# A change to a kernel

A Trainium2 kernel in raw Bass. Each change is traced through the code before it is run; then its result is given, and at the end why.

## The inputs

From the reference program:

~~~python
D_MODEL = 1024
BATCH = 1
SEQ = 512
DEPTH = 2
D_MIX = D_MODEL
D_CONV = D_MIX // 2
CONV_WIDTH = 31
CONV_PAD = CONV_WIDTH // 2
HEAD_DIM = 64
N_Q_HEADS = (D_MIX - D_CONV) // HEAD_DIM
N_KV_HEADS = 2
GQA_GROUP = N_Q_HEADS // N_KV_HEADS
D_ATTN = N_Q_HEADS * HEAD_DIM
D_KV = N_KV_HEADS * HEAD_DIM
D_IN = 2 * D_CONV + D_ATTN + 2 * D_KV
WINDOW = 128
BLOCK = 128
D_FF = 2816
EPS = 1e-6
kernel_name = "hybrid_conformer_conv_swa_alibi_macaron"
_drawn_inputs = setup_inputs
def setup_inputs(seed: int = 0) -> dict:
    key = jax.random.key(seed)
    ks = jax.random.split(key, 24)
    f32 = jnp.float32
    def nrm(k, shape, scale):
        return jax.random.normal(k, shape, f32) * scale
    def gain(k, shape):
        return 1.0 + 0.02 * jax.random.normal(k, shape, f32)
    return {
        "x": jax.random.normal(ks[0], (BATCH, SEQ, D_MODEL), f32),
        "ffn1_norm": gain(ks[1], (DEPTH, D_MODEL)),
        "ffn1_w_gate": nrm(ks[2], (DEPTH, D_MODEL, D_FF), D_MODEL ** -0.5),
        "ffn1_w_up": nrm(ks[3], (DEPTH, D_MODEL, D_FF), D_MODEL ** -0.5),
        "ffn1_w_down": nrm(ks[4], (DEPTH, D_FF, D_MODEL), D_FF ** -0.5),
        "mix_norm": gain(ks[5], (DEPTH, D_MODEL)),
        "w_in": nrm(ks[6], (DEPTH, D_MODEL, D_IN), D_MODEL ** -0.5),
        "conv_w": nrm(ks[7], (DEPTH, CONV_WIDTH, D_CONV), CONV_WIDTH ** -0.5),
        "conv_b": nrm(ks[8], (DEPTH, D_CONV), 0.01),
        "conv_ln_g": gain(ks[9], (DEPTH, D_CONV)),
        "conv_ln_b": nrm(ks[10], (DEPTH, D_CONV), 0.01),
        "attn_sink": nrm(ks[11], (DEPTH, N_Q_HEADS), 0.5),
        "out_norm_conv": gain(ks[12], (DEPTH, D_CONV)),
        "out_norm_attn": gain(ks[13], (DEPTH, D_ATTN)),
        "w_out": nrm(ks[14], (DEPTH, D_MIX, D_MODEL), D_MIX ** -0.5),
        "ffn2_norm": gain(ks[15], (DEPTH, D_MODEL)),
        "ffn2_w_gate": nrm(ks[16], (DEPTH, D_MODEL, D_FF), D_MODEL ** -0.5),
        "ffn2_w_up": nrm(ks[17], (DEPTH, D_MODEL, D_FF), D_MODEL ** -0.5),
        "ffn2_w_down": nrm(ks[18], (DEPTH, D_FF, D_MODEL), D_FF ** -0.5),
        "final_norm": gain(ks[19], (D_MODEL,)),
    }
def setup_inputs(seed=0):
    import zlib
    import numpy as np
    out = dict(_drawn_inputs(seed))
    spreads = {}
    factors = {'ffn1_norm': 4.496,
     'conv_b': 3.895,
     'conv_ln_g': 12.707,
     'conv_ln_b': 27.69,
     'out_norm_conv': 18.704,
     'out_norm_attn': 16.702,
     'ffn2_norm': 7.03,
     'final_norm': 8.002}
    for name, (base, spread) in spreads.items():
        noise = np.random.default_rng([zlib.crc32(name.encode()), seed]).standard_normal(out[name].shape)
        drawn = base * np.exp(spread * noise) if base else spread * noise
        out[name] = __import__('jax').numpy.asarray(drawn.astype(out[name].dtype))
    for name, factor in factors.items():
        out[name] = (out[name] * factor).astype(out[name].dtype)
    return out
~~~

## The kernel

This version passes the check below. Parts that the changes do not touch are left out, as marked.

~~~python
import math
from contextlib import ExitStack
import numpy as np
import concourse.bass as bass
from concourse import mybir
P = 128
D_MODEL, SEQ, DEPTH, D_FF = 1024, 512, 2, 2816
D_CONV, CONV_WIDTH, HEAD_DIM = 512, 31, 64
N_Q_HEADS, N_KV_HEADS = 8, 2
GROUP = N_Q_HEADS // N_KV_HEADS
CONV_PAD = CONV_WIDTH // 2
EPS = 1e-6
MASKED = 1e30
ND = D_MODEL // P
NF = D_FF // P
NC = D_CONV // P
NB = SEQ // P
RING = 4
LINE = 64
BANKS = 4
# ... lines 21 to 41 left out
CONV_W = 24
CONV_B = CONV_W + NC * CONV_WIDTH
LN_G, LN_B, G_CONV, G_ATTN = CONV_B + 4, CONV_B + 8, CONV_B + 12, CONV_B + 16
SINK = CONV_B + 20
N_PAR = SINK + N_Q_HEADS
# ... lines 47 to 51 left out
def keys_of(b):
    first = max(0, b - 1)
# ... lines 54 to 80 left out
            for k in range(len(ATT))]
ATT_BANK[ATT["spread", NB - 1, 0]] = 6
TURNS = list(ATT)
ATT_BEFORE = [next((TURNS[j] for j in range(k - 1, -1, -1) if ATT_BANK[j] == ATT_BANK[k]), None)
# ... lines 85 to 101 stand in the diff
        def sb(name, shape, dt=F32, stack=ctx, align=32):
            return stack.enter_context(nc.sbuf_tensor(name, shape, dt, align_bytes=align))
        def sem(name):
            return ctx.enter_context(nc.semaphore(name))
# ... lines 106 to 112 left out
        par = sb("par", [P, N_PAR])
# ... lines 114 to 122 left out
        x = sb("x", [P, ND, SEQ], align=LINE)
        xs_hi = sb("xs_hi", [P, ND, SEQ], F32R)
        xs_lo = sb("xs_lo", [P, ND, SEQ], F32R)
        stage = sb("stage", [P, RING, 8 * P])
        w_hi = sb("w_hi", [P, RING, 8 * P], F32R)
        w_lo = sb("w_lo", [P, RING, 8 * P], F32R)
        work = sb("work", [P, BANKS, SEQ])
        sq = sb("sq", [P, SEQ])
        sq_sum = sb("sq_sum", [P, SEQ])
# ... lines 132 to 142 left out
        with ExitStack() as region:
# ... lines 144 to 153 left out
            glu = sb("glu", [P, NC, SEQ + 2 * CONV_PAD], F32, region)
# ... lines 155 to 161 left out
        LN_BANK = [6, 3, 6, 2]
# ... lines 163 to 169 left out
        bank = [ctx.enter_context(nc.psum_tensor(f"bank{i}", [P, SEQ], F32)) for i in range(8)]
        side_bank = bank[7]
        conv_bank = [bank[2], bank[3]]
        landed = [sem(f"landed{i}") for i in range(RING)]
# ... lines 174 to 188 left out
        x_summed = sem("x_summed")
        x_kept = sem("x_kept")
# ... lines 191 to 198 left out
        squared = sem("squared")
        sq_added = sem("sq_added")
# ... lines 201 to 208 left out
        padded = sem("padded")
        scaled = sem("scaled")
        out_scaled = sem("out_scaled")
        x_copied = sem("x_copied")
# ... lines 213 to 218 stand in the diff
        qk_hi = sem("qk_hi")
        v_turned = sem("v_turned")
        v_made = sem("v_made")
        scored = sem("scored")
# ... lines 223 to 262 left out
        def prep_no(l, which):
            return l * 3 + which
# ... lines 265 to 277 left out
        V_SLOT = BANKS - 1
        block = ctx.enter_context(nc.Block())
        @block.sync
        def _(sp):
# ... lines 282 to 284 left out
            def ffn_loads(l, which, base):
# ... lines 286 to 289 left out
                if which == 0:
                    sp.wait_ge(x_split, prep_no(l, 0) * ND + ND)
                    sp.dma_start(par[:], params[bass.ds(l, 1)].rearrange("o p n -> p (o n)")).then_inc(par_landed, 16)
                with sp.Fori(0, ND) as m:
                    at = 0
# ... lines 295 to 318 left out
        def _(pool):
# ... lines 320 to 335 left out
            def add_square(prep, m, first=False, of=sq):
                pool.wait_ge(squared, prep * ND + m + 1)
                if not first:
                    pool.wait_ge(sq_added, prep * ND + m)
                start = zero[:, 0:1].to_broadcast([P, SEQ])
                nc.gpsimd.tensor_tensor(sq_sum[:], start if first else sq_sum[:], of[:],
                                        ALU.add).then_inc(sq_added, 1)
            def ffn_steps(l, base, next_prep, last):
                with pool.Fori(0, NF // 2) as i:
                    for j in range(4):
                        low(l, base + i * 4 + j + RING, j)
                at = base + 2 * NF
                for j in range(4):
                    low(l, at + RING + j, j)
                add_square(next_prep, 0, first=True)
                with pool.Fori(1, ND - 1) as m:
                    for j in range(4):
                        low(l, at + m * 4 + RING + j, j)
                    add_square(next_prep, m)
# ... lines 355 to 361 stand in the diff
            pool.wait_ge(first_low, 1)
            pool.sem_inc(split, 1)
            pool.wait_ge(x_split, ND)
# ... lines 365 to 372 stand in the diff
                def add_products(first, count):
                    for n in range(first, first + count):
                        c, t = divmod(n, P_TAPS)
                        if t == 0:
                            continue
                        add = n - c - 1
                        if t > 1:
                            pool.wait_ge(tap_added, l * NC * (P_TAPS - 1) + add)
                        pool.wait_ge(tap_product, l * NC * P_TAPS + n + 1)
                        nc.gpsimd.tensor_tensor(y_conv[:, c, :], y_conv[:, c, :], product[add % 3][:],
                                                ALU.add).then_inc(tap_added, 1)
                def sink_args(b):
                    pool.wait_ge(scores_taken, l * N_UNITS + (b + 1) * 2 * GROUP)
                    nc.gpsimd.tensor_tensor(sink_arg[:, 2 * b:2 * b + 2, :].rearrange("p g c -> p (g c)"),
                                            neg_max[:, 2 * b:2 * b + 2, :].rearrange("p g c -> p (g c)"),
                                            par[:, SINK:SINK + N_Q_HEADS], ALU.add).then_inc(sink_ready, 1)
                def denominators(b):
                    pool.wait_ge(sink_exped, l * NB + b + 1)
                    pool.wait_ge(exped, l * N_UNITS + (b + 1) * 2 * GROUP)
                    nc.gpsimd.tensor_tensor(den[:, 2 * b:2 * b + 2, :].rearrange("p g c -> p (g c)"),
                                            p_sum[:, 2 * b:2 * b + 2, :].rearrange("p g c -> p (g c)"),
                                            sink_exp[:, 2 * b:2 * b + 2, :].rearrange("p g c -> p (g c)"),
                                            ALU.add).then_inc(den_made, 1)
                def add_channel(c):
                    pool.wait_ge(taps_merged, l * NC + c + 1)
                    if c > 1:
                        pool.wait_ge(channels_added, l * (NC - 1) + c - 1)
                    nc.gpsimd.tensor_tensor(channel_sum[:], y_conv[:, 0, :] if c == 1 else channel_sum[:],
                                            y_conv[:, c, :], ALU.add).then_inc(channels_added, 1)
                done = 0
                for t in range(12):
                    mix_low(t)
                    add_products(done, P_SPREAD[t])
                    done += P_SPREAD[t]
                add_products(done, P_SPREAD[12])
                done += P_SPREAD[12]
                add_products(done, P_SPREAD[13])
                done += P_SPREAD[13]
                sink_args(0)
                for g in range(N_GROUPS):
# ... lines 413 to 415 left out
                        denominators(DEN_IN.index(g))
                    late = sum(u // GROUP == g for u in LATE_PRODUCTS)
                    add_products(done, late)
# ... lines 419 to 425 stand in the diff
                    if g >= 4:
                        mix_low(12 + g - 4)
                for s in range(4):
                    low(l, MIX_S + 16 + s + RING, s % RING)
                    for m in (2 * s, 2 * s + 1):
                        pool.wait_ge(evicted, turn_no(l, MIX_T + OUT_A_TURN + m) + 1 + BANKS)
                        nc.gpsimd.tensor_tensor(x[:, m, :], x[:, m, :], work[:, m % BANKS, :],
                                                ALU.add).then_inc(x_half, 1)
                for s in range(4):
                    for m in (2 * s, 2 * s + 1):
                        add_square(prep_no(l, 2), m, first=m == 0, of=x_square[m % 2])
                    low(l, MIX_S + 20 + s + RING, s % RING)
                ffn_steps(l, FFN_SLOTS + MIX_SLOTS, prep_no(l, 3), last=True)
            pool.wait_ge(x_weighted, BY_POOL)
            pool.wait_ge(factors_copied, 1)
            for m in range(BY_POOL):
                nc.gpsimd.tensor_tensor(result[:, m, :], work[:, m, :], std[:], ALU.mult).then_inc(result_p, 1)
        @block.scalar
        def _(act):
            def high(l, n, r, uses):
                act.wait_ge(landed[r], uses * 16 + 16)
                act.wait_ge(used, slot_no(l, n) + 1)
                nc.scalar.activation(w_hi[:, r, :], stage[:, r, :], ACT.Copy).then_inc(hi_made, 1)
            def uses_of(l, n, r):
                return l * (LAYER_SLOTS // RING) + n
            def root(l, name, by_token=False):
                act.wait_ge(stat_made, stat_no(l, name) + 1)
                act.wait_ge(rstd_made, root_no(l, name) + 1)
                to, source = (std_token[:], stat_bank[name][:, 0:NB]) if by_token else (std[:], stat_bank[name][:])
                count = D_CONV if name in ("attn", "var", "conv") else D_MODEL
                nc.scalar.activation(to, source, ACT.Sqrt, bias=eps[:], scale=1.0 / count).then_inc(std_made, 1)
# ... lines 457 to 464 stand in the diff
                        f = i * 2 + j
                        high(l, base + f * 2 + RING, 2 * j, uses_of(l, base // RING + 1 + i, 0))
                        act.wait_ge(evicted, turn_no(l, turns + f * 2) + 1 + BANKS)
# ... lines 468 to 480 stand in the diff
                              xT.rearrange("(k p) n -> p k n", p=P)[:, 2 * i:2 * i + 2, :]).then_inc(x_landed[i], 16)
            act.wait_ge(small_made, 1)
            nc.scalar.activation(std_token[:, 0:1], zero[:], ACT.Copy).then_inc(table_loaded, 1)
            act.wait_ge(gain_landed, 16)
            for m in range(ND):
                if m % 2 == 0:
                    act.wait_ge(x_landed[m // 2], 16)
                nc.scalar.activation(xs_hi[:, m, :], x[:, m, :], ACT.Copy,
                                     scale=gain0[:, m:m + 1]).then_inc(x_hi_made, 1)
            def square_x(m):
                to = square_bank(m) if m else sq_sum
                if m > len(SQUARE_BANKS):
                    act.wait_ge(sq_added, m - len(SQUARE_BANKS) + 1)
                nc.scalar.activation(to[:], x[:, m, :], ACT.Square).then_inc(squared, 1)
            square_x(0)
            act.wait_ge(hi_made, 1)
            high(0, 1, 1, 0)
            for m in range(1, 4):
                square_x(m)
            high(0, 2, 2, 0)
            for m in range(4, 7):
                square_x(m)
            high(0, 3, 3, 0)
# ... lines 504 to 511 stand in the diff
                def tile_ready(t):
                    act.wait_ge(evicted, turn_no(l, MIX_T + t) + 1 + BANKS)
                def scaled_ready(t):
                    act.wait_ge(scaled, scaled_no(l, t) + 1)
                def gate_tanh(t):
                    scaled_ready(t)
                    nc.scalar.activation(in_bank(t)[:], in_bank(t)[:], ACT.Tanh, scale=0.5).then_inc(tanh_made, 1)
# ... lines 519 to 526 left out
                def exp_scores(g, c):
# ... lines 528 to 531 left out
                    nc.scalar.activation(unit, unit, ACT.Exp, bias=neg_max[:, g, c:c + 1], scale=-1.0,
# ... lines 533 to 543 left out
                def products(first, count):
                    for n in range(first, first + count):
                        c, t = divmod(n, P_TAPS)
                        add = n - c - 1
                        tile_ready(2 * c + 1)
                        at = CONV_W + c * CONV_WIDTH + V_TAPS + t
                        if t and add >= 3:
                            act.wait_ge(tap_added, l * NC * (P_TAPS - 1) + add - 2)
                        to = y_conv[:, c, :] if t == 0 else product[add % 3][:]
                        nc.scalar.activation(to, glu[:, c, V_TAPS + t:V_TAPS + t + SEQ], ACT.Copy,
                                             scale=par[:, at:at + 1]).then_inc(tap_product, 1)
                def keep_turned(g, c):
                    n = keys_of(g // 2)[1]
                    act.wait_ge(turned, l * N_UNITS + g * GROUP + c + 1)
                    if g >= PT_SLOTS and c == 0:
# ... lines 559 to 565 stand in the diff
                    mix_high(t)
                    name = IN_TILES[t]
                    if name[0] == "g":
                        gate_tanh(t)
                    elif name == "k":
# ... lines 571 to 576 stand in the diff
                for c in range(3):
                    exp_scores(0, c)
                products(done, P_SPREAD[12])
                done += P_SPREAD[12]
# ... lines 581 to 583 left out
                products(done, P_SPREAD[13])
                done += P_SPREAD[13]
# ... lines 586 to 588 left out
                nc.scalar.activation(v[:], side_bank[:].rearrange("p (b d) -> p b d", d=P), ACT.Copy).then_inc(v_made, 1)
                for c in range(3):
                    exp_scores(2, c)
                def square_channels(c):
                    act.wait_ge(centred, l * NC + c + 1)
                    nc.scalar.activation(channel_squares[c], y_conv[:, c, :], ACT.Square).then_inc(y_squared, 1)
                def high_attention(c, half):
                    at = slice(half * SEQ // 2, (half + 1) * SEQ // 2)
                    nc.scalar.activation(xs_hi[:, c, at], y_attn[:, c, at], ACT.Copy,
                                         scale=par[:, G_ATTN + c:G_ATTN + c + 1]).then_inc(y_hi_made, 1)
# ... lines 599 to 623 left out
                for c in range(NC):
                    nc.scalar.activation(squares[:, c, :], y_attn[:, c, :], ACT.Square).then_inc(y_squared, 1)
                root(l, "var", by_token=True)
                def activate_channels(c):
                    to = bank[LN_BANK[c]][:]
# ... lines 629 to 631 left out
                    nc.scalar.activation(to, y_conv[:, c, :], ACT.Silu,
                                         bias=par[:, LN_B + c:LN_B + c + 1],
                                         scale=par[:, LN_G + c:LN_G + c + 1]).then_inc(ln_silu, 1)
                    act.wait_ge(ln_silu, l * NC + c + 1)
                    nc.scalar.activation(y_hi[:, c, :], to, ACT.Copy,
                                         scale=par[:, G_CONV + c:G_CONV + c + 1]).then_inc(y_hi_made, 1)
# ... lines 638 to 652 left out
                for m in range(ND):
                    act.wait_ge(x_made, l * ND + m + 1)
                    new_x = in_bank(m)[:]
                    nc.scalar.activation(x[:, m, :], new_x, ACT.Copy).then_inc(x_copied, 1)
                    nc.scalar.activation(xs_hi[:, m, :], new_x, ACT.Copy,
                                         scale=par[:, G_FFN2 + m:G_FFN2 + m + 1]).then_inc(x_hi_made, 1)
# ... lines 659 to 663 left out
                ffn_steps(l, FFN_SLOTS + MIX_SLOTS, FFN_TURNS + MIX_TURNS, "ffn2", last=True)
            summed = (DEPTH * 2 - 1) * ND
            for m in range(BY_POOL):
                act.wait_ge(x_kept, summed + m + 1)
                nc.scalar.activation(work[:, m, :], x[:, m, :], ACT.Copy,
                                     scale=par[:, G_NEXT + m:G_NEXT + m + 1]).then_inc(x_weighted, 1)
# ... lines 670 to 678 left out
        def _(dve):
# ... lines 680 to 696 left out
            def split_x(prep, m, gain, gain_at):
                dve.wait_ge(x_hi_made, prep * ND + m + 1)
# ... lines 699 to 701 left out
            def low_sum(l, name):
                dve.wait_ge(sum_high, sum_no(l, name) + 1)
                nc.vector.tensor_tensor(sum_lo[:], sq_sum[:], sum_hi[:].bitcast(F32), ALU.subtract).then_inc(sum_split, 1)
# ... lines 705 to 716 left out
            def tile_summed(l, slot):
                dve.wait_ge(used, slot_no(l, slot) + 1 + RING)
            def scale_tile(b, w, inc=1):
                nc.vector.tensor_tensor(work[:, w, :], bank[b][:], rstd[:], ALU.mult).then_inc(evicted, inc)
            def own(l, turn):
                dve.wait_ge(evicted, turn_no(l, turn) + 1 + BANKS)
            def ffn_steps(l, base, turns, h_base, prep, name, gain_at, last=False):
                low_sum(l, name)
                recip(l, name)
                with dve.Fori(0, NF // 2) as i:
                    rstd_ready(l, name)
                    for j in range(2):
# ... lines 729 to 735 left out
                        nc.vector.tensor_tensor(work[:, 2 * j + 1, :], work[:, 2 * j, :], work[:, 2 * j + 1, :],
                                                ALU.mult).then_inc(h_made, 1)
                        dve.wait_ge(h_made, h_no + 1)
                        nc.vector.tensor_scalar(chunk(h_hi, f), work[:, 2 * j + 1, :], 1.0, None,
                                                ALU.mult).then_inc(h_hi_made, 1)
# ... lines 741 to 744 left out
                for m in range(ND):
                    new_x, no = bank[m % BANKS][:], (2 * l + h_base // NF) * ND + m + 1
                    tile_summed(l, base + 2 * NF + m * 4 + 3)
                    nc.vector.scalar_tensor_tensor(new_x, new_x, 0.5, x[:, m, :], ALU.mult,
                                                   ALU.add).then_inc(x_summed, 1)
                    dve.wait_ge(x_summed, no)
# ... lines 751 to 756 stand in the diff
                            dve.wait_ge(sq_added, prep * ND + m)
                            nc.vector.tensor_tensor(sq[:], new_x, x[:, m, :], ALU.mult).then_inc(squared, 1)
# ... lines 759 to 767 stand in the diff
                                                   ALU.subtract).then_inc(x_split, 1)
            def high_x(m, gain, gain_at):
                nc.vector.tensor_scalar(chunk(xs_hi, m), chunk(x, m), column(gain, gain_at + m), None,
                                        ALU.mult).then_inc(x_hi_made, 1)
            dve.wait_ge(landed[0], 16)
            nc.vector.tensor_scalar(w_hi[:, 0, :], stage[:, 0, :], 1.0, None, ALU.mult).then_inc(hi_made, 1)
# ... lines 774 to 779 left out
            for m in range(1, ND):
                dve.wait_ge(squared, m + 1)
                if m > 1:
                    dve.wait_ge(sq_added, m)
                nc.vector.tensor_tensor(sq_sum[:], sq_sum[:], square_bank(m)[:],
                                        ALU.add).then_inc(sq_added, 2 if m == 1 else 1)
            for l in range(DEPTH):
                ffn_steps(l, 0, 0, 0, prep_no(l, 1), "ffn1", G_MIX)
# ... lines 788 to 796 left out
                def own_tile(t):
                    own(l, turn(t))
                def scale_in_place(t):
                    in_summed(t)
                    to = in_bank(t)[:]
                    if IN_TILES[t][0] == "q":
                        c = int(IN_TILES[t][1])
                        nc.vector.scalar_tensor_tensor(to, to, q_scale[:, c:c + 1], rstd[:], ALU.mult,
                                                       ALU.mult).then_inc(scaled, 1)
                    else:
                        nc.vector.tensor_tensor(to, to, rstd[:], ALU.mult).then_inc(scaled, 1)
                def open_gate(t):
                    dve.wait_ge(tanh_made, l * NC + t // 2 + 1)
                    nc.vector.scalar_tensor_tensor(gate_scale[:], in_bank(t)[:], 1.0, rstd[:], ALU.add,
                                                   ALU.mult).then_inc(evicted, 1)
                def gated(t):
                    in_summed(t)
                    own_tile(t - 1)
                    nc.vector.scalar_tensor_tensor(glu[:, t // 2, CONV_PAD:CONV_PAD + SEQ], in_bank(t)[:], 0.5,
                                                   gate_scale[:], ALU.mult, ALU.mult).then_inc(evicted, 1)
# ... lines 817 to 825 left out
                    nc.vector.tensor_tensor(lo, in_bank(t)[:], hi.bitcast(F32), ALU.subtract).then_inc(evicted, 1)
                def taps(first, count):
                    for n in range(first, first + count):
                        c, t = V_ORDER[n]
# ... lines 830 to 847 stand in the diff
                def bias_scores(g, c, first_tap=0, n_taps=0):
                    b, kv = divmod(g, 2)
                    first, n = keys_of(b)
                    at = (first - (b - 1)) * P
# ... lines 852 to 855 left out
                    if n_taps:
                        taps(first_tap, n_taps)
                    else:
                        dve.sem_inc(scores_seen, 1)
                    nc.vector.tensor_tensor_reduce(
                        out=probs[g % PROBS][:, c, 0:n * P], in0=att_bank("scores", g, c)[:, 0:n * P],
                        in1=dist[:, at:at + n * P], scale=slope(kv, c),
                        scalar=neg_sink[:, kv * GROUP + c:kv * GROUP + c + 1], op0=ALU.add, op1=ALU.min,
# ... lines 864 to 868 left out
                def normalise(b):
                    dve.wait_ge(o_made, l * NB + b + 1)
                    dve.wait_ge(factors_kept, l * NB + b + 1)
                    nc.vector.tensor_tensor(y_attn[:, :, b * P:(b + 1) * P],
# ... lines 873 to 878 stand in the diff
                    other = slice(HEAD_DIM * (1 - kv), HEAD_DIM * (2 - kv))
                    nc.vector.memset(k_hi[other, kv, :].bitcast(F32), 0.0).then_inc(k_padded, 1)
                    nc.vector.memset(k_lo[other, kv, :].bitcast(F32), 0.0).then_inc(k_padded, 1)
                nc.vector.tensor_scalar(neg_sink[:], par[:, SINK:SINK + N_Q_HEADS], -1.0, None,
# ... lines 883 to 889 stand in the diff
                for t in range(13):
                    name = IN_TILES[t]
                    if name[0] == "a":
                        gated(t)
                        taps(done, V_SPREAD[t])
                    else:
                        scale_in_place(t)
                        taps(done, min(2, V_SPREAD[t]))
                        if name[0] == "g":
                            open_gate(t)
                        elif name == "k":
# ... lines 901 to 903 left out
                        taps(done + min(2, V_SPREAD[t]), max(0, V_SPREAD[t] - 2))
                    done += V_SPREAD[t]
                for c in range(3):
                    bias_scores(0, c)
                taps(done, V_SPREAD[13])
                done += V_SPREAD[13]
# ... lines 910 to 913 left out
                nc.vector.tensor_tensor(work[:, V_SLOT, :], in_bank(13)[:], rstd[:], ALU.mult).then_inc(evicted, 3)
# ... lines 915 to 921 left out
                def add_channel_squares(c):
# ... lines 923 to 925 left out
                    nc.vector.tensor_tensor(channel_squares[0], channel_squares[0], channel_squares[c],
                                            ALU.add).then_inc(squares_added, 1)
                def split_attention(c, half):
                    at = slice(half * SEQ // 2, (half + 1) * SEQ // 2)
                    dve.wait_ge(y_hi_made, l * 3 * NC + half * NC + c + 1)
                    nc.vector.scalar_tensor_tensor(xs_lo[:, c, at], y_attn[:, c, at],
                                                   par[:, G_ATTN + c:G_ATTN + c + 1],
                                                   xs_hi[:, c, at].bitcast(F32), ALU.mult,
                                                   ALU.subtract).then_inc(y_split, 1)
                def centre(c):
                    nc.vector.scalar_tensor_tensor(y_conv[:, c, :], stat_bank["mean"][:], -1.0 / D_CONV,
                                                   y_conv[:, c, :], ALU.mult, ALU.add).then_inc(centred, 1)
                for u, (g, c) in enumerate(UNITS):
                    if u + LEAD < N_UNITS:
                        late = LATE_TAPS[u] if u < len(LATE_TAPS) else 0
                        bias_scores(*UNITS[u + LEAD], done, late)
                        done += late
                        if V_NO[2, V_TAPS - 1] < done <= V_NO[2, V_TAPS - 1] + late:
                            merge(2)
                    elif u < len(LATE_TAPS):
                        taps(done, LATE_TAPS[u])
                        done += LATE_TAPS[u]
# ... lines 948 to 951 left out
                    if u == len(LATE_TAPS):
                        merge(3)
                        dve.wait_ge(taps_merged, l * NC + NC)
# ... lines 955 to 968 stand in the diff
                    out_summed(16, m)
                    nc.vector.tensor_tensor(work[:, m % BANKS, :], in_bank(m)[:], rstd[:],
                                            ALU.mult).then_inc(evicted, 1)
                def scale_channels(c):
                    dve.wait_ge(y_squared, l * 3 * NC + c + 1)
                    nc.vector.tensor_tensor(y_conv[:, c, :], y_conv[:, c, :], stat_bank["var"][:],
                                            ALU.mult).then_inc(ln_scaled, 1)
                def add_result_squares(n):
                    for c in range(1, NC):
# ... lines 978 to 980 left out
                        to = channel_squares[0] if n else squares[:, 0, :]
                        of = bank[LN_BANK[c]][:] if n else squares[:, c, :]
                        nc.vector.tensor_tensor(to, to, of, ALU.add).then_inc(result_added, 1)
# ... lines 984 to 1015 left out
                def split_new_x(m):
                    dve.wait_ge(x_hi_made, prep_no(l, 2) * ND + m + 1)
# ... lines 1018 to 1020 left out
                for m in range(ND):
                    out_summed(20, m)
                    nc.vector.tensor_tensor(in_bank(m)[:], in_bank(m)[:], rstd[:], ALU.mult).then_inc(out_scaled, 1)
                    dve.wait_ge(x_half, l * ND + m + 1)
                    dve.wait_ge(out_scaled, l * ND + m + 1)
                    nc.vector.tensor_tensor(in_bank(m)[:], in_bank(m)[:], x[:, m, :], ALU.add).then_inc(x_made, 1)
# ... lines 1027 to 1029 left out
                ffn_steps(l, FFN_SLOTS + MIX_SLOTS, FFN_TURNS + MIX_TURNS, NF, prep_no(l, 3), "ffn2", G_NEXT,
                          last=l == DEPTH - 1)
# ... lines 1032 to 1038 left out
        def _(pe):
# ... lines 1040 to 1044 left out
            def weights(r, i):
                at = slice(i * P, (i + 1) * P)
# ... lines 1047 to 1053 left out
            def x_statistic(l, name):
                pe.wait_ge(sum_split, sum_no(l, name) + 1)
                every = ones_r[:]
                nc.tensor.matmul(stat_bank[name][:], every, sum_hi[:], start=True, stop=False)
                nc.tensor.matmul(stat_bank[name][:], every, sum_lo[:], start=False, stop=True).then_inc(stat_made, 1)
            def sum_tokens(to, of):
                for b in range(NB):
                    last = nc.tensor.matmul(to[:, b:b + 1], of[:, b * P:(b + 1) * P], ones[:, 0:1],
                                            start=True, stop=True)
                last.then_inc(stat_made, 1)
            def spread_factors(l, name, to=None):
                pe.wait_ge(rstd_made, root_no(l, name) + 2)
                to, factors = to or stat_bank[name], rstd_token[:, int(name != "var"), :]
                for b in range(NB):
                    last = nc.tensor.matmul(to[:, b * P:(b + 1) * P], factors[:, b:b + 1].to_broadcast([P, P]),
                                            ident[:], start=True, stop=True)
                last.then_inc(spread, 1)
            def model_tile(l, n, r, turn, b, prep=None, part=(0, ND), between=None):
                first, end = part
# ... lines 1073 to 1077 left out
                for k in range(first, end):
                    if prep is not None:
                        pe.wait_ge(x_split, prep * ND + k + 1)
                    last = triple(bank[b][:], *weights(r, k - first), xs_hi[:, k, :], xs_lo[:, k, :], k == 0,
# ... lines 1082 to 1089 left out
            def first_tiles(turn):
# ... lines 1091 to 1098 left out
                def low_high(j, k):
                    last = nc.tensor.matmul(bank[j][:], weights(j, k)[1], xs_hi[:, k, :], start=False, stop=k == ND - 1)
# ... lines 1101 to 1125 left out
            def ffn_steps(l, base, turns, h_base, prep, name, next_prep):
                first = l == 0 and name == "ffn1"
# ... lines 1128 to 1135 left out
                for m in range(ND):
# ... lines 1137 to 1142 left out
                    for n, count in enumerate(DOWN):
                        take(l, base + 2 * NF + m * 4 + n)
                        pe.wait_ge(h_split, l * 2 * NF + h_base + f + count)
                        for k in range(count):
                            last = triple(bank[m % BANKS][:], *weights(n, k), h_hi[:, f, :], h_lo[:, f, :], f == 0,
# ... lines 1148 to 1152 left out
            for l in range(DEPTH):
                ffn_steps(l, 0, 0, 0, prep_no(l, 0), "ffn1", prep_no(l, 1))
                def in_tile(t, between=None):
                    model_tile(l, MIX_S + t, t % RING, MIX_T + t, IN_BANKS[t % BANKS], prep_no(l, 1) if t == 0 else None,
                               between=between)
# ... lines 1158 to 1171 left out
                def scores(g, c):
                    b, kv = divmod(g, 2)
                    first, n = keys_of(b)
                    k = ATT["scores", g, c]
                    q, keys = slice(b * P, (b + 1) * P), slice(first * P, (first + n) * P)
                    to = att_bank("scores", g, c)[:, 0:n * P]
# ... lines 1178 to 1183 left out
                def turn_weights(g, c):
# ... lines 1185 to 1188 left out
                    for i in range(n):
                        last = nc.tensor.transpose(att_bank("turned", g, c)[:, i * P:(i + 1) * P],
                                                   probs[g % PROBS][:, c, i * P:(i + 1) * P], ident[:])
                    last.then_inc(turned, 1)
                def weigh_values(b, i):
                    first, n = keys_of(b)
# ... lines 1195 to 1197 left out
                    for kv in range(N_KV_HEADS):
                        rows = slice(HEAD_DIM * kv, HEAD_DIM * (kv + 1))
                        last = nc.tensor.matmul(side_bank[rows, :], v[:, first + i, rows],
                                                pt[:, (2 * b + kv) % PT_SLOTS, i, :, :].rearrange("p c q -> p (c q)"),
                                                start=i == 0, stop=i == n - 1, tile_position=(0, HEAD_DIM * kv))
                    if i == n - 1:
                        last.then_inc(o_made, 1)
                def spread_denominators(b):
                    pe.wait_ge(r_den_made, l * NB + b + 1)
                    bank_taken(ATT["spread", b, 0])
                    for c in range(GROUP):
                        for kv in range(N_KV_HEADS):
                            rows = slice(HEAD_DIM * kv, HEAD_DIM * (kv + 1))
                            last = nc.tensor.matmul(att_bank("spread", b, 0)[rows, c * P:(c + 1) * P],
                                                    r_den[:, 2 * b + kv, c:c + 1].to_broadcast([P, HEAD_DIM]),
                                                    ident[:], start=True, stop=True, tile_position=(0, HEAD_DIM * kv))
                    last.then_inc(factors_spread, 1)
                def out_tile(first_slot, m, hi, lo, done, between):
                    s = first_slot + m // 2
                    for c in range(NC):
                        if m == 0:
                            pe.wait_ge(y_split, l * 3 * NC + done + c + 1)
                        last = triple(in_bank(m)[:], *weights(s % RING, 4 * (m % 2) + c),
                                      hi[:, c, :], lo[:, c, :], c == 0, c == NC - 1)
                        if c == NC - 1:
                            last.then_inc(used if m % 2 else half_used, 1)
                        if (m, c) in between:
                            between[m, c]()
                def attention_tiles(between):
                    take(l, MIX_S + 16)
                    for half in range(2):
                        at = slice(half * SEQ // 2, (half + 1) * SEQ // 2)
                        for m in range(2):
                            if half == 0:
                                open_bank(l, MIX_T + OUT_A_TURN + m)
                            for c in range(NC):
                                if m == 0:
                                    pe.wait_ge(y_split, l * 3 * NC + half * NC + c + 1)
                                last = triple(in_bank(m)[:, at], *weights(16 % RING, 4 * m + c),
                                              xs_hi[:, c, at], xs_lo[:, c, at], c == 0, c == NC - 1)
                            if half:
                                last.then_inc(used if m else half_used, 1)
# ... lines 1240 to 1245 left out
                def channel_tiles(between):
                    for m in range(ND):
                        if m % 2 == 0:
                            take(l, MIX_S + 20 + m // 2)
                        if m >= BANKS:
                            pe.wait_ge(x_split, prep_no(l, 2) * ND + m - BANKS + 1)
# ... lines 1252 to 1260 left out
                def attention_statistic():
                    pe.wait_ge(result_added, (l * 2 + 1) * (NC - 1))
                    sum_tokens(stat_bank["attn"], squares[:, 0, :])
                def conv_statistic():
# ... lines 1265 to 1271 stand in the diff
                half_tile(12, 1)
                pe.wait_ge(k_padded, l * 5 + 5)
                for c in range(3):
                    scores(0, c)
# ... lines 1276 to 1284 left out
                pe.wait_ge(std_made, root_no(l, "mix") + 1)
                for b in range(NB):
                    last = nc.tensor.transpose(side_bank[:, b * P:(b + 1) * P], work[:, V_SLOT, b * P:(b + 1) * P],
                                               ident[:])
                last.then_inc(v_turned, 1)
                for c in range(1, GROUP):
                    scores(2, c)
                for u, (g, c) in enumerate(UNITS):
                    turn_weights(g, c)
                    if u + LEAD < N_UNITS:
                        scores(*UNITS[u + LEAD])
                    if u == 0:
                        pe.wait_ge(v_made, l + 1)
                    if u in WEIGH_AT:
# ... lines 1299 to 1305 stand in the diff
                attention_tiles({(2, 1): lambda: spread_factors(l, "var"),
                                 (2, 2): attention_statistic, (3, 0): lambda: spread_factors(l, "attn")})
                channel_tiles({(0, 1): conv_statistic, (1, 2): lambda: spread_factors(l, "conv")})
                pe.wait_ge(x_split, prep_no(l, 2) * ND + ND - 2)
                ffn_steps(l, FFN_SLOTS + MIX_SLOTS, FFN_TURNS + MIX_TURNS, NF, prep_no(l, 2), "ffn2", prep_no(l, 3))
            for of in (sq_sum, sq):
                if of is sq_sum:
                    pe.wait_ge(sq_added, (DEPTH * 3 + 1) * ND - 1)
                else:
                    add_zeros(bank[0], ZERO_SQUARE, True)
                    pe.wait_ge(squared, (DEPTH * 3 + 1) * ND)
                for b in range(NB):
                    last = nc.tensor.matmul(side_bank[:, b:b + 1], of[:, b * P:(b + 1) * P], ones[:, 0:1],
                                            start=of is sq_sum and b == 0, stop=of is sq and b == NB - 1)
            last.then_inc(stat_made, 1)
            add_zeros(bank[0], ZERO_ROOT, True)
            spread_factors(DEPTH, "ffn1")
            spread_factors(DEPTH, "ffn1", bank[0])
# ... lines 1324 to 1349 left out
        both = np.stack([tiles_of(a[f"{ffn}_w_gate"], P), tiles_of(a[f"{ffn}_w_up"], P)], axis=2)
# ... lines 1351 to 1378 left out
~~~

## The check

Each version is built for the chip and then run in the instruction-level simulator with its race detector on. The run must end, and the outputs must be finite and agree with the reference within bounds. A version can fail by a data race, a semaphore race, a deadlock, NaN or inf, wrong values, a read of memory that it has not written, or a refusal by the build. The simulator fills memory that was never written with NaN and refuses most reads of bytes that still belong to an earlier tile. The race detector takes semaphore waits and drains, with what follows from them, as order. Queue order serves between TensorE's matmuls and transposes, except in the row-tile case below; on another engine it does not order a compute instruction's write after an earlier compute instruction's read, whatever the distance. It also counts as data races, when nothing orders them, two engines on one PSUM bank and 32-partition quadrant, reads included; two matmuls from different row tiles of one tiling mode into one bank and quadrant; and two Pool instructions in which different Q7 cores both read or both write the same 16 partitions, the cores being counted from each operand's start partition. A wait on an engine's compute instruction covers its earlier compute instructions. Most reads of SBUF or PSUM bytes last written under another tensor's name are refused, padding included.

## Change 1, to the kernel above

~~~diff
--- before.py
+++ after.py
@@ -85,17 +85,22 @@
               for k in range(len(ATT))]
 V_TAPS = 21
 P_TAPS = CONV_WIDTH - V_TAPS
-V_ORDER = ([(0, t) for t in range(8)]
-           + [tap for t in range(13) for tap in ((1, t), (0, 8 + t))]
-           + [tap for t in range(8) for tap in ((2, t), (1, 13 + t))]
-           + [tap for t in range(13) for tap in ((3, t), (2, 8 + t))]
-           + [(3, 13 + t) for t in range(8)])
+V_ADDS = V_TAPS - 1
+V_ORDER = ([(0, t) for t in range(1, 9)]
+           + [tap for t in range(1, 13) for tap in ((1, t), (0, 8 + t))]
+           + [(1, t) for t in range(13, 16)]
+           + [tap for t in range(1, 6) for tap in ((2, t), (1, 15 + t))]
+           + [(2, t) for t in range(6, 9)]
+           + [tap for t in range(1, 13) for tap in ((3, t), (2, 8 + t))]
+           + [(3, t) for t in range(13, 21)])
 V_NO = {tap: n for n, tap in enumerate(V_ORDER)}
-V_SPREAD = [0, 0, 4, 5, 6, 6, 6, 6, 5, 5, 5, 5, 3, 2]
-P_SPREAD = [0, 0, 2, 3, 3, 3, 3, 3, 3, 3, 3, 2, 2, 2]
-LATE_PRODUCTS = range(0, 24, 3)
-LATE_TAPS = [0, 1, 0, 1] + [1] * 16 + [2, 2, 2]
-assert len(V_NO) == NC * V_TAPS and sum(V_SPREAD) + 2 + sum(LATE_TAPS) == NC * V_TAPS
+MERGE_BEFORE = {(1, 13): 0, (2, 6): 1}
+FIRST_TAP_AT = {1: 0, 3: 1, 7: 2, 9: 3}
+V_SPREAD = [0, 3, 5, 6, 6, 7, 5, 6, 5, 6, 5, 6, 4, 2]
+P_SPREAD = [0, 1, 3, 3, 3, 3, 3, 3, 3, 3, 3, 2, 2, 2]
+LATE_PRODUCTS = range(0, 18, 3)
+LATE_TAPS = [0] + [0, 1] * 5 + [1] * 7
+assert len(V_NO) == NC * V_ADDS and sum(V_SPREAD) + 2 + sum(LATE_TAPS) == NC * V_ADDS
 assert sum(P_SPREAD) + len(LATE_PRODUCTS) == NC * P_TAPS
 def encoder(nc, xT, first_gain, params, w_gu, w_down, w_in, w_out, out):
     with ExitStack() as ctx:
@@ -213,6 +218,7 @@
         scores_seen = sem("scores_seen")
         tanh_made = sem("tanh_made")
         tapped = sem("tapped")
+        first_tapped = sem("first_tapped")
         tap_product = sem("tap_product")
         tap_added = sem("tap_added")
         taps_merged = sem("taps_merged")
@@ -355,7 +361,6 @@
                 if not last:
                     for j in range(4):
                         low(l, at + ND * 4 + j, j)
-                    add_square(next_prep, ND - 1)
             pool.wait_ge(small_made, 1)
             pool.wait_ge(x_landed[2], 16)
             pool.sem_inc(split, RING - 1)
@@ -365,8 +370,6 @@
             for l in range(DEPTH):
                 for j in range(0 if l else 1, RING):
                     low(l, j, j)
-                if l:
-                    add_square(prep_no(l, 0), ND - 1)
                 ffn_steps(l, 0, prep_no(l, 1), last=False)
                 def mix_low(s):
                     low(l, MIX_S + s + RING, s % RING)
@@ -419,7 +422,7 @@
                     done += late
                     if g == 1:
                         add_channel(1)
-                    elif g == 4:
+                    elif g == 3:
                         add_channel(2)
                     if g == 4:
                         sink_args(3)
@@ -457,8 +460,12 @@
             def high_sum(l, name):
                 act.wait_ge(sq_added, (sum_no(l, name) + 1) * ND)
                 nc.scalar.activation(sum_hi[:], sq_sum[:], ACT.Copy).then_inc(sum_high, 1)
+            def square_last(prep):
+                act.wait_ge(x_summed, (prep // 3 * 2 + prep % 3) * ND)
+                nc.scalar.activation(side_bank[:], bank[(ND - 1) % BANKS][:], ACT.Square).then_inc(squared, 1)
             def ffn_steps(l, base, turns, name, last):
-                high_sum(l, name)
+                if name == "ffn2" or l == 0:
+                    high_sum(l, name)
                 root(l, name)
                 with act.Fori(0, NF // 2) as i:
                     for j in range(2):
@@ -468,13 +475,16 @@
                         nc.scalar.activation(work[:, 2 * j, :], work[:, 2 * j, :], ACT.Silu).then_inc(silu_made, 1)
                         high(l, base + f * 2 + 1 + RING, 2 * j + 1, uses_of(l, base // RING + 1 + i, 0))
                 at = base + 2 * NF
-                def down(m):
-                    for j in range(4):
+                def down(m, first, end):
+                    for j in range(first, end):
                         high(l, at + m * 4 + RING + j, j, uses_of(l, at // RING + 1 + m, 0))
                 with act.Fori(0, ND - 1) as m:
-                    down(m)
+                    down(m, 0, RING)
                 if not last:
-                    down(ND - 1)
+                    down(ND - 1, 0, RING - 1)
+                    square_last(prep_no(l, 1))
+                    high_sum(l, "mix")
+                    down(ND - 1, RING - 1, RING)
             act.dma_start(gain0[:], first_gain).then_inc(gain_landed, 16)
             for i in range(4):
                 act.dma_start(x[:, 2 * i:2 * i + 2, :],
@@ -504,8 +514,11 @@
             square_x(7)
             for l in range(DEPTH):
                 if l:
-                    for j in range(RING):
+                    for j in range(RING - 1):
                         high(l, j, j, uses_of(l, 0, 0))
+                    square_last(prep_no(l, 0))
+                    high_sum(l, "ffn1")
+                    high(l, RING - 1, RING - 1, uses_of(l, 0, 0))
                 ffn_steps(l, 0, 0, "ffn1", last=False)
                 def mix_high(s):
                     high(l, MIX_S + s + RING, s % RING, uses_of(l, (MIX_S + s) // RING + 1, 0))
@@ -559,7 +572,14 @@
                         act.wait_ge(o_made, l * NB + (g - PT_SLOTS) // 2 + 1)
                     src = att_bank("turned", g, c)[:, 0:n * P].rearrange("p (k q) -> p k q", q=P)
                     nc.scalar.activation(pt[:, g % PT_SLOTS, 0:n, c, :], src, ACT.Copy).then_inc(pt_made, 1)
-                high_sum(l, "mix")
+                def first_tap(c):
+                    tile_ready(2 * c + 1)
+                    if c > 1:
+                        act.wait_ge(taps_merged, l * NC + c - 1)
+                    at = CONV_W + c * CONV_WIDTH
+                    nc.scalar.activation(conv_bank[c % 2][:], glu[:, c, 0:SEQ], ACT.Identity,
+                                         bias=par[:, CONV_B + c:CONV_B + c + 1],
+                                         scale=par[:, at:at + 1]).then_inc(first_tapped, 1)
                 root(l, "mix")
                 done = 0
                 for t in range(12):
@@ -571,6 +591,8 @@
                         high_k(t)
                     elif name[0] == "q":
                         high_qk(t, q_hi[:, int(name[1]), :])
+                    if t in FIRST_TAP_AT:
+                        first_tap(FIRST_TAP_AT[t])
                     products(done, P_SPREAD[t])
                     done += P_SPREAD[t]
                 high_qk(12, q_hi[:, 3, :])
@@ -751,6 +773,10 @@
                     if last and m == ND - 1:
                         dve.wait_ge(squared, prep * ND + ND)
                     nc.vector.tensor_copy(x[:, m, :], new_x).then_inc(x_kept, 1)
+                    if m == ND - 1 and not last:
+                        dve.wait_ge(sq_added, prep * ND + m)
+                        dve.wait_ge(squared, prep * ND + m + 1)
+                        nc.vector.tensor_tensor(sq_sum[:], sq_sum[:], side_bank[:], ALU.add).then_inc(sq_added, 1)
                     if last:
                         if m < ND - 1:
                             dve.wait_ge(x_kept, no)
@@ -759,9 +785,10 @@
                         continue
                     nc.vector.tensor_scalar(xs_hi[:, m, :], new_x, par[:, gain_at + m:gain_at + m + 1], None,
                                             ALU.mult).then_inc(x_hi_made, 1)
-                    dve.wait_ge(x_kept, no)
-                    dve.wait_ge(sq_added, prep * ND + m)
-                    nc.vector.tensor_tensor(sq[:], new_x, x[:, m, :], ALU.mult).then_inc(squared, 1)
+                    if m < ND - 1:
+                        dve.wait_ge(x_kept, no)
+                        dve.wait_ge(sq_added, prep * ND + m)
+                        nc.vector.tensor_tensor(sq[:], new_x, x[:, m, :], ALU.mult).then_inc(squared, 1)
                     dve.wait_ge(x_hi_made, prep * ND + m + 1)
                     nc.vector.scalar_tensor_tensor(xs_lo[:, m, :], new_x, par[:, gain_at + m:gain_at + m + 1],
                                                    xs_hi[:, m, :].bitcast(F32), ALU.mult,
@@ -830,18 +857,15 @@
                         to = conv_bank[c % 2][:]
                         h = glu[:, c, t:t + SEQ]
                         w = par[:, CONV_W + c * CONV_WIDTH + t:CONV_W + c * CONV_WIDTH + t + 1]
-                        if t == 0:
-                            own_tile(2 * c + 1)
-                            if c > 1:
-                                merge(c - 2)
-                                dve.wait_ge(taps_merged, l * NC + c - 1)
-                            nc.vector.tensor_scalar(to, h, w, par[:, CONV_B + c:CONV_B + c + 1], ALU.mult,
-                                                    ALU.add).then_inc(tapped, 1)
+                        if (c, t) in MERGE_BEFORE:
+                            merge(MERGE_BEFORE[c, t])
+                        if t == 1:
+                            dve.wait_ge(first_tapped, l * NC + c + 1)
                         else:
-                            dve.wait_ge(tapped, l * NC * V_TAPS + V_NO[c, t - 1] + 1)
-                            nc.vector.scalar_tensor_tensor(to, h, w, to, ALU.mult, ALU.add).then_inc(tapped, 1)
+                            dve.wait_ge(tapped, l * NC * V_ADDS + V_NO[c, t - 1] + 1)
+                        nc.vector.scalar_tensor_tensor(to, h, w, to, ALU.mult, ALU.add).then_inc(tapped, 1)
                 def merge(c):
-                    dve.wait_ge(tapped, l * NC * V_TAPS + V_NO[c, V_TAPS - 1] + 1)
+                    dve.wait_ge(tapped, l * NC * V_ADDS + V_NO[c, V_TAPS - 1] + 1)
                     dve.wait_ge(tap_added, (l * NC + c + 1) * (P_TAPS - 1))
                     nc.vector.tensor_tensor(y_conv[:, c, :], y_conv[:, c, :], conv_bank[c % 2][:],
                                             ALU.add).then_inc(taps_merged, 1)
@@ -873,6 +897,7 @@
                                             side_bank[:].rearrange("p (c q) -> p c q", q=P),
                                             token_factors[:].rearrange("p (c q) -> p c q", q=P),
                                             ALU.mult).then_inc(o_evicted, 1)
+                low_sum(l, "mix")
                 nc.vector.memset(glu[:, :, 0:CONV_PAD], 0.0).then_inc(padded, 1)
                 nc.vector.memset(glu[:, :, CONV_PAD + SEQ:], 0.0).then_inc(padded, 1)
                 for kv in range(N_KV_HEADS):
@@ -883,7 +908,6 @@
                                         ALU.mult).then_inc(neg_sink_made, 1)
                 dve.wait_ge(padded, l * 2 + 2)
                 dve.wait_ge(neg_sink_made, l + 1)
-                low_sum(l, "mix")
                 recip(l, "mix")
                 rstd_ready(l, "mix")
                 done = 0
@@ -955,14 +979,14 @@
                         dve.wait_ge(channels_added, l * (NC - 1) + NC - 2)
                         nc.vector.tensor_tensor(channel_sum[:], channel_sum[:], y_conv[:, NC - 1, :],
                                                 ALU.add).then_inc(channels_added, 1)
-                    if u == 28:
+                    if u == 24:
                         dve.wait_ge(stat_made, stat_no(l, "mean") + 1)
-                    if 28 <= u < 32:
-                        centre(u - 28)
+                    if 24 <= u < 28:
+                        centre(u - 24)
                     if u == 31:
                         for i in range(NC):
                             split_attention(i, 0)
-                assert done == NC * V_TAPS, done
+                assert done == NC * V_ADDS, done
                 def out_a(m):
                     if m >= BANKS:
                         dve.wait_ge(x_half, l * ND + m - BANKS + 1)
@@ -1265,7 +1289,7 @@
                     pe.wait_ge(result_added, (l + 1) * 2 * (NC - 1))
                     sum_tokens(stat_bank["conv"], channel_squares[0])
                 in_tile(0)
-                in_tile(1, {4: lambda: x_statistic(l, "mix")})
+                in_tile(1, {0: lambda: x_statistic(l, "mix")})
                 for t in range(2, 12):
                     in_tile(t)
                 half_tile(12, 0)
@@ -1299,7 +1323,7 @@
                         weigh_values(*WEIGH_AT[u])
                     if u in SPREAD_AT:
                         spread_denominators(SPREAD_AT.index(u))
-                    if u == 28:
+                    if u == 22:
                         channel_mean()
                 for i in range(keys_of(NB - 1)[1]):
                     weigh_values(NB - 1, i)
~~~

### Trace

1. The hunks, in order.
- Constants: `V_ADDS` = 20, `V_ORDER` without tap 0, `MERGE_BEFORE`, `FIRST_TAP_AT`, new spreads.
- New semaphore `first_tapped`.
- Pool: both `add_square(..., ND - 1)` calls removed (`squared`, `sq_added`, `sq_sum`, `sq`); `add_channel(2)` moves to g = 3.
- ScalarE: `square_last` reads `bank[3]`, writes `side_bank` = `bank[7]`, waits on `x_summed`, increments `squared`; `high_sum` for "mix" and for "ffn1" of layer 1 moves between ring slots 2 and 3.
- ScalarE: `first_tap` writes `conv_bank[c % 2]` (banks 2, 3) from `glu` and `par`.
- VectorE `ffn_steps`: at m = 7, not last, adds `side_bank` into `sq_sum`; its own square is dropped there.
- VectorE `taps`, `merge`: counts on `V_ADDS`, tap 1 waits on `first_tapped`.
- `low_sum(l, "mix")` moves ahead of the memsets; `centre` moves to u = 24..27.
- TensorE: `x_statistic` after k = 0 of tile 1; `channel_mean` at u = 22.

2. Do the asserts hold? `V_ORDER` has 8+24+3+10+3+24+8 = 80 = 4·20 entries, and each channel gets taps 1..20 in rising order. `V_SPREAD` sums to 66, `LATE_TAPS` to 5+7 = 12, and 66+2+12 = 80. `P_SPREAD` sums to 1+27+6 = 34, `range(0, 18, 3)` has 6 members, total 40 = 4·10. Both asserts hold.

3. Are the new operands legal? `square_last` and `first_tap` write fp32 to PSUM from ScalarE. The new `tensor_tensor(sq_sum[:], sq_sum[:], side_bank[:], ALU.add)` has one PSUM tensor input. The Trainium skill's page "PSUM — Partial Sum Buffer" allows 4-byte ScalarE writes and at most one PSUM tensor input on VectorE. The removed Pool calls carried only waits on `squared` and `sq_added`. No SBUF or PSUM tensor is added.

4. Do the counts on `squared` and `sq_added` still fit? Layer 0, ffn1, prep = 1. The prologue leaves both at 8. VectorE squares m = 0..6, giving `squared` 9..15. Pool adds m = 0 and `Fori(1, ND - 1)`, giving `sq_added` 9..15. `square_last(1)` waits `x_summed` ≥ (0·2+1)·8 = 8, which equals `no` = 0·8+7+1 = 8, and raises `squared` to 16. That wait covers VectorE's earlier instructions, so increment 16 follows 15. VectorE waits `sq_added` ≥ 15 and `squared` ≥ 16, then raises `sq_added` to 16. For prep = 3 (layer 0, ffn2) the wait is (1·2+0)·8 = 16 = `no`, and the values are 31 and 32. For prep = 4 it is (2+1)·8 = 24 = `no` of layer 1, ffn1. The arithmetic is consistent on all three trips.

5. Who touches `bank[3]` once `x_summed` reaches 8? At m = 7, `new_x` = `bank[7 % 4]` = `bank[3]`, all 128 partitions. VectorE runs, with `last` false:
- `scalar_tensor_tensor(new_x, new_x, 0.5, ...).then_inc(x_summed, 1)`, value 8;
- `dve.wait_ge(x_summed, no)`;
- `if last and m == ND - 1: dve.wait_ge(squared, prep * ND + ND)`, not emitted;
- `nc.vector.tensor_copy(x[:, m, :], new_x).then_inc(x_kept, 1)`, a read of `bank[3]`;
- only then the new waits on `sq_added` 15 and `squared` 16.

ScalarE runs `act.wait_ge(x_summed, 8)` and `activation(side_bank[:], bank[3][:], ACT.Square)`, also a read of `bank[3]`.

6. Is the copy ordered before the Square? The Square waits on the increment of the instruction ahead of the copy, which covers nothing later. It has no wait on `x_kept`. Its neighbours before it are three `high` calls, which wait on `landed[j]` and on `used` ≥ `slot_no(l, at+32+j)`+1, j = 0..2. VectorE's `tile_summed` adds `RING` to mean that slot `at+31` is finished, so these waits stand for slots `at+28..at+30`. They are TensorE events that precede the sum of tile 7 and so precede the copy. No path leads from the copy to the Square.

7. Is the Square ordered before the copy? The copy's preceding waits are `used` and `x_summed`. The highest `squared` wait reached by then lies below 16. The wait for 16 is placed after the copy, whereas the `last` branch has its wait before the copy. The later reads of `new_x`, for `xs_hi` and `xs_lo`, do come after that wait and are ordered. The copy and the Square are released by the same increment and read the same bank in all four quadrants. The same PSUM page states that ScalarE and VectorE reads of one bank and quadrant collide, and the check counts such a pair as a data race. It arises at the end of ffn1 in layer 0, and again at preps 3 and 4.

8. Is `side_bank` safe around the Square? Earlier VectorE accesses are covered by `x_summed` 8. VectorE reads it after `squared` 16. `x_statistic(l, "mix")` waits on `sum_split`, which follows `sum_high`, which follows `sq_added`, so a TensorE write from that statistic comes after the read. `stat_bank`, `square_bank` and `sum_no` are left out.

9. Can the new ScalarE order block? `square_last` needs tile 7 summed, whose weights came from `down(m)` of the loop. `high_sum` needs the sum from step 4, which needs Pool's add for m = 6. Slot 3's `high` follows and feeds mix tile 3 only. No cycle appears in these lines.

10. `first_tap` against the VectorE taps. `done` after t = 1..9 is 3, 8, 14, 20, 27, 32, 38, 43, 49.
- c = 0: `tile_ready(1)` waits on `evicted` from `gated(1)`, which covers the pad memsets of `glu`, the moved `low_sum` and VectorE's ffn reads of bank 2.
- c = 1: (1,1) has index 8, in t = 3, matching `FIRST_TAP_AT[3]`.
- c = 2: `merge(0)` stands before index 32, at t = 7, and needs `tap_added` 9, product n = 9, made by t = 4. `first_tap(2)` waits `taps_merged` 1 before rewriting bank 2; (2,1) is index 35.
- c = 3: `merge(1)` stands before index 45, at t = 9, and needs `tap_added` 18, n = 19, made at t = 8. (3,1) is index 48, after it.

Each rewrite of a conv bank waits for the merge that reads it. `IN_TILES` and `IN_BANKS` are left out.

11. The late schedule. `V_NO[2, 20]` = 71; from 68, late taps at u = 2, 4, 6, 8 reach 72, so `merge(2)` is emitted at u = 8, and Pool's `add_channel(2)` waits for `taps_merged` 3. `merge(3)` comes at u = 18 and needs the last product, u = 15, group 3, which Pool adds ahead of `add_channel(2)`. `centre` at u = 24 waits on `stat_made` for "mean". The body of `channel_mean` is left out. All of this runs after the point in step 7.

12. Weighing. The asserts and operands give no ground for a refusal, and the counts give none for a deadlock or semaphore race before the end of ffn1. The pair in steps 5 to 7, VectorE's `tensor_copy` and ScalarE's Square on `bank[3]`, is unordered on every schedule and is the first changed code to run. The run should stop there with a data race, a PSUM bank conflict.

Verdict before the run: it fails with a data race (chance of passing: 4 in 100).

### Result

The version failed with a data race.

~~~text
PsumBankConflict: PSUM bank conflict (core 0): Activation READ(bank3) and the earlier DVE READ(bank3) both use PSUM bank 3, partitions 0-31, and nothing orders them: the earlier instruction is DVE instruction #181 and engine Activation is only synchronized with DVE instructions through #180.
Prior Instruction I-2929 : DVE TensorCopy wait:S[x_summed]>=8 out=[dt.float32@x_set+3584:[[4096, 128], [1, 512]]] in=[dt.float32@bank3_set:[[512, 128], [1, 512]]]  update:S[x_kept]++1
Current Instruction I-1451 : ACT Activation wait:S[x_summed]>=8 out=[dt.float32@bank7_set:[[512, 128], [1, 512]]] in=[dt.float32@bank3_set:[[512, 128], [1, 512]], 0, 1, 0] func=ActivationFunctionType.Square  update:S[squared]++1
~~~

## Trying a fix

Steps 5 to 7 found it. The earlier party, DVE instruction #181, is the `tensor_copy` of `bank3` that raises `x_kept`; the Square waits for `x_summed` 8, so Activation is synchronized only through #180. Waiting on `x_kept` instead supplies the order, at all three trips of `square_last`.

~~~diff
--- before.py
+++ after.py
@@ -462,5 +462,5 @@
                 nc.scalar.activation(sum_hi[:], sq_sum[:], ACT.Copy).then_inc(sum_high, 1)
             def square_last(prep):
-                act.wait_ge(x_summed, (prep // 3 * 2 + prep % 3) * ND)
+                act.wait_ge(x_kept, (prep // 3 * 2 + prep % 3) * ND)
                 nc.scalar.activation(side_bank[:], bank[(ND - 1) % BANKS][:], ACT.Square).then_inc(squared, 1)
             def ffn_steps(l, base, turns, name, last):
~~~

`x_kept` rises once per tile like `x_summed`, so 8, 16 and 24 still fit. The Square now follows the copy, and VectorE's wait on `squared` keeps its later `bank[3]` reads after the Square. The copy needs nothing from the Square, so no cycle arises. That wait also stands in for the dropped wait on `x_kept`. The remaining risk is a fault hidden so far in the earlier `channel_mean` and `centre`, whose banks and buffers rest partly on left-out lines. Chance of passing: 72 in 100.

The patched version passed the check.

The run confirms that the wait on `x_kept` orders the pair at every trip and that no second fault shows in the check; the patched version was not run on a chip. The patch cures the fault and keeps the whole change. It gives up only the freedom to start the Square before the copy ends. VectorE's wait on `squared`, moved ahead of the `tensor_copy`, would also order the pair; that was not tried.

## Why change 1 failed

The deciding rule comes from the check and from the Trainium skill's page "PSUM — Partial Sum Buffer": two engines may not access one bank and quadrant unordered, reads included. That page reports such a collision on trn2 as an error status with mostly wrong read data, so a run on the chip would be at risk too whenever the reads overlap. Before the change VectorE squared tile 7 itself, so no ScalarE instruction read the bank there.

The trace in hindsight. Steps 5 to 7 decided it and hold. Step 6 inferred what the `used` waits in `high` stand for from `tile_summed`, with `slot_no` left out; the message agrees that nothing orders the pair. Step 9 was wrong in one detail: at prep 3, `high(l, RING - 1, RING - 1, ...)` makes a weight slot of ffn1 in layer 1, so slot 3 does not feed mix tile 3 there. The outcome did not turn on it. Steps 8, 10 and 11 rested on left-out lines (`stat_bank`, `IN_BANKS`, `channel_mean`), and the failing run stopped before most of what they cover. The patched version keeps `first_tap`, the late schedule and the write to `side_bank`, which settles those doubts for the check only. The trace named no second fault, and the run of the patched version showed none.

To carry over. When a change adds a second engine's access to a PSUM bank, list every access the first engine makes to the same bank and 32-partition quadrant after the increment being waited on. Each one, reads included, must be ordered before or after the new access, by semaphore waits or drains or what follows from them.
